# Two transformer-like layers with recurrence, pooling, attention, MLP and embedding gates

A Trainium2 kernel in Tile, and a series of changes to it. Each change is traced through the code, then its result is given.

`run` walks a list of weight steps: it loads weight blocks, splits each into a `hi` and a `lo` half, and calls a step function that issues the matmuls into PSUM banks. Work that follows a product is deferred with `after(n, fn)` into `later`, keyed by step number, and emitted when `state["step"]` reaches that key; what remains is emitted by the `while later` loop at the end. In the last gated-embedding block, `last` applies a Tanh to one 512-column quarter, adds the gated term into `h`, squares `h` into `ssq` and, except in the final quarter, stores `h` times the gain in `hg`; `finish` then normalizes and sends the output. The Tanh goes to the pair from `wtiles()`: `W[0]` is a tile of tag `u` with `bufs=1`, and `W[1]` is the fixed tile `ph["w2"]`. Semaphores and slot waits come from the order in which the code emits the accesses to each tile.

## The inputs

The reference program's inputs, by name, type and shape:

~~~text
x: float32 [1, 256, 2048]
p: float32 [2, 1, 256, 256]
ln_mix_g: float32 [2, 2048]
ab_w_in: float32 [1, 2048, 3072]
ab_conv_w: float32 [1, 4, 1024]
ab_conv_b: float32 [1, 1024]
ab_w_rgate: float32 [1, 16, 64, 64]
ab_b_rgate: float32 [1, 1024]
ab_w_igate: float32 [1, 16, 64, 64]
ab_b_igate: float32 [1, 1024]
ab_lambda: float32 [1, 1024]
ab_pool_w: float32 [1, 4, 256, 256]
ab_pool_scale: float32 [1, 1024]
ab_w_out: float32 [1, 2048, 2048]
c_w_in: float32 [1, 2048, 5168]
c_cmp_pos_k: float32 [1, 32, 128]
c_cmp_w1_k: float32 [1, 32, 128, 512]
c_cmp_w2_k: float32 [1, 512, 128]
c_cmp_pos_v: float32 [1, 32, 128]
c_cmp_w1_v: float32 [1, 32, 128, 512]
c_cmp_w2_v: float32 [1, 512, 128]
c_w_out: float32 [1, 2048, 2048]
ln_mlp_g: float32 [2, 2048]
mlp_w_up: float32 [2, 2048, 8192]
mlp_w_down: float32 [2, 8192, 2048]
ln_ple_g: float32 [2, 2048]
ple_w_gate: float32 [2, 2048, 2048]
ple_w_proj: float32 [2, 256, 2048]
ln_final_g: float32 [2048]
~~~

## The kernel

This version passes the check below. Parts that the changes do not touch are left out, as marked.

~~~python
from contextlib import ExitStack
import numpy as np
import concourse.bass as bass
import concourse.tile as tile
from concourse import mybir
from concourse._compat import with_exitstack
F32 = mybir.dt.float32
F32R = mybir.dt.float32r
AF = mybir.ActivationFunctionType
OP = mybir.AluOpType
P = 128
T = 256
D = 2048
KD = D // P
FF = 8192
NH = 16
NKV = 4
HD = 128
NC = 15
EPS = 1e-6
MASK = 1.0e33
LOWEST = -3.0e38
GELU_C = 0.7978845608028654
GELU_S = 0.044715 ** 0.5
QSCALE = HD ** -0.5
SLOPES = [2.0 ** (-0.5 * (h + 1)) for h in range(NH)]
WINDOWS = (2, 4, 8, 16)
KCAT = 528
G_MIX, G_MLP, G_PLE = 0, 32, 64
V_CONV, V_CONVB, V_BR, V_BI, V_LAM, V_POOL = 0, 32, 40, 48, 56, 64
# ... lines 31 to 34 left out
    def put(at, i, keys):
        d = (i * P + p) - keys[None, :]
        dmat[:, at:at + len(keys)] = np.where(d >= 0, d, MASK)
# ... lines 38 to 57 left out
    def tiles(w):
        w = np.asarray(w)
        n = min(4, w.shape[0] // P)
        return w.reshape(-1, n, P, w.shape[1] // 512, 512).transpose(3, 0, 2, 1, 4)
    def blocks(w):
        w = np.asarray(w)
        return w.reshape(w.shape[0] // T, 2, P, 2, 2, 512).transpose(3, 0, 2, 1, 4, 5).reshape(
            2, w.shape[0] // T, P, 4, 512)
# ... lines 66 to 93 left out
def trunk(ctx: ExitStack, tc: tile.TileContext, a: dict, out: bass.AP):
    nc = tc.nc
    pool = lambda name, bufs, **kw: ctx.enter_context(tc.tile_pool(name=name, bufs=bufs, **kw))
# ... lines 97 to 105 left out
    def bank():
        return psp.tile([P, 512], F32, name="ps")
    def big(dt=F32R, shape=(P, 8, 512)):
        return bigp.tile(list(shape), dt, name="big")
    def utile():
        return sm.tile([P, 4, T], F32, name="u", bufs=1)
    def ttile():
        return sm.tile([P, T], F32, name="t", bufs=12)
    def bc(x, n):
        return x[:, None, :].to_broadcast([P, n, x.shape[-1]])
    gains = cp.tile([P, 96], F32, name="gains")
    h = cp.tile([P, 2, D], F32, name="h")
    ssq = cp.tile([P, 2, 4], F32, name="ssq")
    rs = cp.tile([P, 4, 2], F32, name="rs")
    jk = cp.tile([P, 512], F32, name="jk")
    vecs = cp.tile([P, 72], F32, name="vecs")
    posT = cp.tile([P, 64], F32, name="posT")
    rowok = cp.tile([P, 1], F32, name="rowok")
    ident = cp.tile([P, P], F32, name="ident")
    ones = cp.tile([P, P], F32, name="ones")
    epsb = cp.tile([P, 1], F32, name="epsb")
    acc = cp.tile([P, T], F32, name="acc")
    nc.gpsimd.memset(ones, 1.0)
    nc.gpsimd.memset(epsb, EPS)
    warm = cp.tile([P, 1], F32, name="warm")
    act.activation(warm, epsb, AF.Exp)
    nc.sync.dma_start(gains, a["gains"])
    xT = big(F32, (P, KD, T))
    def load_x(k0, k1):
        nc.sync.dma_start(xT[:, k0:k1, :], a["xT"][:, k0:k1, :])
    steps = []
    later = {}
    state = {"dma": 0, "sum": 0, "hi": 0, "lo": 0, "step": 0}
    loads, halves = [], []
    LOOK, AHEAD, SUMS = 3, 3, 4
    def emit_dma(u):
        ld = loads[u]
        ld["raw"] = rawp.tile([P, 4, 512], F32, name="raw")
        nk, w = ld["nk"], ld["w"]
        if u >= 4:
            nc.sync.dma_start(ld["raw"][:, :nk, :w], ld["src"])
            return
        for k, n in ((0, 1), (1, 1), (2, 2)) if u == 0 else ((0, 2), (2, 2)):
            load_x(4 * u + k, 4 * u + k + n)
            nc.sync.dma_start(ld["raw"][:, k:k + n, :w], ld["src"][:, k:k + n, :])
    def dmas(upto):
        while state["dma"] < len(loads) and state["dma"] <= upto:
            emit_dma(state["dma"])
            state["dma"] += 1
    def emit_sum(s):
        if "add" in halves[s]:
            u = halves[s]["at"][0]
            dmas(u)
            halves[s]["src"] = halves[s]["add"](loads[u]["raw"])
    def emit_hi(s):
        u, k0, nk = halves[s]["at"]
        dmas(u + AHEAD - 1)
        w = loads[u]["w"]
        if "add" not in halves[s]:
            at = k0 if isinstance(k0, slice) else slice(k0, k0 + nk)
            halves[s]["src"] = loads[u]["raw"][:, at, :w]
        halves[s]["hi"] = hip.tile([P, 2, 512], F32R, name="hi")
        for k in (slice(0, 1), slice(1, nk)) if s == 0 else (slice(0, nk),):
            act.activation(halves[s]["hi"][:, k, :w], halves[s]["src"][:, k, :], AF.Copy)
    def emit_lo(s):
        lo = halves[s]["lo"] = lop.tile([P, 2, 512], F32R, name="lo")
        src = halves[s]["src"]
        nk, w = src.shape[1], src.shape[2]
        for k in (slice(0, 1), slice(1, nk)) if s == 0 else (slice(0, nk),):
            dve.tensor_tensor(lo[:, k, :w], src[:, k, :], halves[s]["hi"][:, k, :w].bitcast(F32), op=OP.subtract)
    def splits(which, upto):
        while state[which] < len(halves) and state[which] <= upto:
            {"sum": emit_sum, "hi": emit_hi, "lo": emit_lo}[which](state[which])
            state[which] += 1
    def add_load(src, fns):
        nk, w = src.shape[1], src.shape[2]
        u = len(loads)
        loads.append({"src": src, "nk": nk, "w": w})
        for n, fn in enumerate(fns):
            halves.append({"at": (u, 2 * n, min(2, nk - 2 * n))})
            steps.append(("w", len(halves) - 1, fn))
    def add_blocks(src, parts):
        u = len(loads)
        loads.append({"src": src, "nk": 4, "w": 512})
        for k0, nk, add, fn in parts:
            halves.append({"at": (u, k0, nk)} if add is None else {"at": (u, k0, nk), "add": add})
            steps.append(("w", len(halves) - 1, fn))
    def add_hook(fn):
        steps.append(("h", None, fn))
    def after(n, fn):
        later.setdefault(state["step"] + n, []).append(fn)
    def stages(n, fns, at=0, every=1.0):
        for j in range(n):
            for i, f in enumerate(fns):
                after(at + int(j * every) + i, lambda f=f, j=j: f(j))
    def run():
        for kind, s, fn in steps:
            if kind == "h":
                fn()
                continue
            ahead = s + min(s, LOOK - 1)
            splits("sum", s + SUMS)
            splits("hi", ahead)
            splits("lo", s)
            fn(halves[s]["hi"], halves[s]["lo"])
            now = state["step"]
            for f in later.pop(now, []):
                f()
            splits("lo", ahead)
            state["step"] += 1
            halves[s].clear()
        while later:
            now = min(later)
            state["step"] = now
            for f in later.pop(now):
                f()
    def linear(w, c0, groups, X, done, order=None, packed=()):
        nk = w.shape[3]
        K = w.shape[1] * nk
        order = order or range(K)
        j0 = 0
        for G in groups:
            box = {}
            def half(hi, lo, j0=j0, G=G, n0=0, box=box):
                if n0 == 0:
                    box["b"] = Banks(bank() for _ in range((G + 1) // 2 if j0 in packed else G))
                    box["b"].packed = j0 in packed
                for kk in range(2):
                    x = X(order[n0 + kk])
                    first, last = n0 + kk == 0, n0 + kk == K - 1
                    for j in range(G):
                        cols = slice(j * P, (j + 1) * P)
                        if j0 in packed:
                            b = box["b"][j // 2][:, (j % 2) * T:(j % 2 + 1) * T]
                            mm = ((hi, 0), (hi, T), (lo, 0))
                            for n, (wt, x0) in enumerate(mm):
                                pe.matmul(b, lhsT=wt[:, kk, cols], rhs=x[:, x0:x0 + T], start=first and n == 0 and j % 2 == 0,
                                          stop=last and n == 2, skip_group_check=True)
                            continue
                        b = box["b"][j]
                        pe.matmul(b, lhsT=hi[:, kk, cols], rhs=x, start=first, stop=False, skip_group_check=True)
                        pe.matmul(b[:, T:], lhsT=lo[:, kk, cols], rhs=x[:, :T], start=False, stop=last,
                                  skip_group_check=True)
                if n0 == K - 2:
                    done(j0, box["b"])
            at_, col = divmod(c0 + j0 * P, 512)
            for n0 in range(0, K, nk):
                fns = [lambda hi, lo, f=half, nq=n0 + 2 * n: f(hi, lo, n0=nq) for n in range(nk // 2)]
                add_load(w[at_, order[n0] // nk][:, :, col:col + G * P], fns)
            j0 += G
    class Banks(list):
        packed = False
    class Sums:
        def __init__(self, banks):
            self.banks, self.packed, self.t = banks, banks.packed, {}
        def copy(self, j):
            if not self.packed:
                self.t[j] = ttile()
                act.activation(self.t[j], self.banks[j][:, T:], AF.Copy)
        def psum(self, j):
            return self.banks[j // 2][:, (j % 2) * T:(j % 2 + 1) * T]
        def add(self, j, dst=None):
            if self.packed:
                self.t[j] = ttile()
            dst = self.t[j] if dst is None else dst
            if self.packed:
                dve.tensor_copy(dst, self.psum(j))
            else:
                dve.tensor_tensor(dst, self.banks[j][:, :T], self.t[j], op=OP.add)
        def times(self, j, r, dst=None):
            if self.packed:
                self.t[j] = ttile()
                src = self.psum(j)
            else:
                self.add(j)
                src = self.t[j]
            dve.tensor_tensor(self.t[j] if dst is None else dst, src, r, op=OP.mult)
    def square(k):
        t = acc if k == 0 else ttile()
        act.activation(t, xT[:, k, :], AF.Square)
        return t
    def sum_up(k, t):
        if k:
            dve.tensor_tensor(acc, acc, t, op=OP.add)
    def rstd_first(st, key, at):
        std = ttile()
        def first():
            b = bank()
            pe.matmul(b[:, :T], lhsT=ones, rhs=acc, start=True, stop=True)
            act.activation(std, b[:, :T], AF.Sqrt, scale=1.0 / D, bias=epsb)
        def second():
            st[key] = sm.tile([P, T], F32, name="rstd", bufs=2)
            dve.reciprocal(st[key], std)
# ... lines 299 to 301 left out
    def mean_square():
        dve.tensor_reduce(MS, ssq, axis=mybir.AxisListType.X, op=OP.add)
    def r2_of():
        mean_square()
        dve.tensor_scalar(R2, MS, 1.0 / D, EPS, op0=OP.mult, op1=OP.add)
        dve.reciprocal(R2, R2)
    def rstd_of():
        mean_square()
        act.activation(RSTD, MS, AF.Sqrt, scale=1.0 / D, bias=epsb)
        dve.reciprocal(RSTD, RSTD)
        dve.tensor_scalar(HALF, RSTD, 0.5, None, op0=OP.mult)
    def spread(st, key):
# ... lines 314 to 318 left out
        st[key] = sm.tile([P, T], F32, name="rstd", bufs=2)
        act.activation(st[key], b[:, :T], AF.Copy)
    def new_x(n=16):
        ts = []
        def X(k):
            while len(ts) <= k // 8:
                ts.append(big())
            return ts[k // 8][:, k % 8, :]
        X.tiles = ts
        return X
    def split_hi(dst, src, **kw):
        act.activation(dst[:, :T], src, AF.Copy, **kw)
    def split_lo(dst, src):
        dve.tensor_tensor(dst[:, T:], src, dst[:, :T].bitcast(F32), op=OP.subtract)
    W = lambda name, l=0: a[name][l]
    X0 = new_x()
    Y = new_x()
    ab = {}
    l0 = ExitStack()
    lp = l0.enter_context(tc.tile_pool(name="lp", bufs=1))
    invc = lp.tile([P, 4, 16], F32, name="invc")
    bdr = lp.tile([P, 2, 8, P], F32, name="bdr")
# ... lines 341 to 352 left out
    def load_pw(q):
        ab["pw"] = lp.tile([P, 2, 2, T], F32, name="pw")
        for i in range(2):
            nc.scalar.dma_start(ab["pw"][:, i], a["ab_pool_w"][:, 2 * q + i])
    def start_x():
        squares = {}
        def early(k):
            gk = gains[:, k:k + 1]
            split_hi(X0(k), xT[:, k, :], scale=gk)
            dve.scalar_tensor_tensor(X0(k)[:, T:], xT[:, k, :], gk, X0(k)[:, :T].bitcast(F32),
                                     op0=OP.mult, op1=OP.subtract)
        def sq(k):
            squares[k] = square(k)
# ... lines 366 to 370 left out
        for n in range(16):
            after(5 + n // 4, lambda n=n: (sq(n), sum_up(n, squares.pop(n))))
        load0()
        after(6, lru_consts)
    def lru_consts():
        gp = nc.gpsimd
        lam = vecs[:, V_LAM:V_LAM + 8]
        v = cp.tile([P, 8, 8], F32, name="lrus")
# ... lines 379 to 393 left out
        c = ab["c"] = cp.tile([P, 3, 8], F32, name="lruc")
        for i, f in enumerate((-8.0, -16.0, 8.0)):
            gp.tensor_scalar(c[:, i, :], sp, f, None, op0=OP.mult)
    def lru_done(g):
        def done(j0, banks):
# ... lines 399 to 410 left out
            def put(j):
                ts.times(j, ab["rstd"], xr(j))
            def last_tap(j):
                act.activation(xc(j), xr(j), AF.Identity, scale=vec(V_CONV + 24, j), bias=vec(V_CONVB, j))
# ... lines 415 to 422 left out
            def gates(j):
                b = box.pop(j)
                act.activation(a_[:, j, :], b[:, :T], AF.Sigmoid, bias=vec(V_BR, j))
                act.activation(t_[:, j, :], b[:, T:], AF.Sigmoid, bias=vec(V_BI, j))
            def gated(j):
                dve.tensor_tensor(xc(j), t_[:, j, :], xc(j), op=OP.mult)
            def decay(j):
                r = a_[:, j, :]
                act.activation(m_[:, j, :], r, AF.Tanh, scale=col(2, j))
                act.activation(t_[:, j, :], r, AF.Exp, scale=col(1, j))
                act.activation(r, r, AF.Exp, scale=col(0, j))
            def grown(j):
                dve.scalar_tensor_tensor(m_[:, j, :], t_[:, j, :], 1.0, m_[:, j, :], op0=OP.add, op1=OP.mult)
            def root():
                act.activation(m_, m_, AF.Sqrt)
            def scan(j):
                dve.tensor_tensor(m_[:, j, :], m_[:, j, :], xc(j), op=OP.mult)
                dve.tensor_tensor_scan(xr(j), a_[:, j, :], m_[:, j, :], 0.0, op0=OP.mult, op1=OP.add)
# ... lines 441 to 445 left out
    def pool_done(q):
        def done(j0, banks):
# ... lines 448 to 450 left out
            def scale(j):
                if j == 0:
                    box["u"] = box["src"] = utile()
                ts.times(j, ab["rstd"], box["u"][:, j, :])
            def level(lev):
                t0 = 2 if lev == 2 * q + 2 else 0
                sh = 1 << (lev - 1)
                src, dst = box["src"], bufs[lev % 2]
# ... lines 459 to 480 left out
            def mixed_hi(half):
                for jc in range(2):
                    k = 2 * (2 * q + half) + jc
                    split_hi(Y(8 + k), box["b%d" % half][:, jc * T:(jc + 1) * T], scale=vecs[:, V_POOL + k:V_POOL + k + 1])
            def mixed(half):
                for jc in range(2):
                    k = 2 * (2 * q + half) + jc
                    dve.scalar_tensor_tensor(Y(8 + k)[:, T:], box["b%d" % half][:, jc * T:(jc + 1) * T],
                                             vecs[:, V_POOL + k:V_POOL + k + 1], Y(8 + k)[:, :T].bitcast(F32),
                                             op0=OP.mult, op1=OP.subtract)
# ... lines 491 to 496 left out
    def gelu_square(x, tmp):
        act.activation(tmp, x, AF.Square, scale=GELU_S)
    def gelu_inner(x, tmp):
        dve.scalar_tensor_tensor(tmp, tmp, 1.0, x, op0=OP.add, op1=OP.mult)
# ... lines 501 to 505 left out
            def put(j):
                ts.times(j, ab["rstd"])
                t1[j] = ttile()
            def product(j):
                dve.scalar_tensor_tensor(t1[j], t1[j], 1.0, ts.t[j], op0=OP.add, op1=OP.mult)
                dve.scalar_tensor_tensor(t1[j], t1[j], 0.5, ab["hl"][:, 4 * q + j, :], op0=OP.mult, op1=OP.mult)
            def split(j):
                split_hi(y(j), t1[j])
                split_lo(y(j), t1[j])
# ... lines 515 to 522 left out
    PLAIN, OWNR = (("Q2", "P3"), ("P4", "C4")), ("Q1", "Q5", "P7", "P6")
    ph = {}
    ph["close"] = lambda: ph["mp"].close()
    def begin():
        ph["B"], ph["sets"] = [], 0
    def tools():
        mp = ph["mp"] = ExitStack()
        pool_ = mp.enter_context(tc.tile_pool(name="mp", bufs=1))
# ... lines 531 to 534 left out
        S = big()
        ph["S"] = [S[:, 4 * i:4 * i + 4, :].rearrange("p a n -> p (a n)").rearrange(
            "p (i s n) -> p i s n", i=2, s=4) for i in range(2)]
        ph["f"] = pool_.tile([P, 2, 4, P], F32, name="f")
        ph["fx"] = pool_.tile([P, 2, 2, T], F32, name="fx")
        ph["pT"] = pool_.tile([P, 2, 512], F32R, name="pT")
    def wtiles():
        return utile().rearrange("p a b -> p (a b)").rearrange("p (n c) -> p n c", c=512), ph["w2"]
    def mm_set(src, order, X, post, own=(), S=None, between={}, hooks={}, by_n=None):
        B, n_set = ph["B"], ph["sets"]
        ph["sets"] += 1
        order = list(order)
        roles = {r: (i + 4 * n_set) % 8 for i, r in enumerate(PLAIN[0] + PLAIN[1] + OWNR)}
        begun = set()
        owned = [p for p in order if p in own]
        last = {r: owned[-1] if r in OWNR else order[-1] for r in roles if owned or r not in OWNR}
        w = {}
        def acc_of(r):
            while len(B) <= roles[r]:
                B.append(bank())
            return B[roles[r]]
        def product(r, x, hi, lo, n, end):
            b = acc_of(r)
            x_hi, x_lo = x
            pe.matmul(b, lhsT=x_hi, rhs=hi[:, n, :], start=r not in begun, stop=False, skip_group_check=True)
            pe.matmul(b, lhsT=x_lo, rhs=hi[:, n, :], start=False, stop=False, skip_group_check=True)
            pe.matmul(b, lhsT=x_hi, rhs=lo[:, n, :], start=False, stop=end, skip_group_check=True)
            begun.add(r)
        def A(p, k, t):
            x = X(2 * p + k)
            return x[:, t * P:(t + 1) * P], x[:, T + t * P:T + (t + 1) * P]
        def plain(p, k):
            def fn(hi, lo):
                for n in range(2):
                    for t in range(2):
                        product(PLAIN[t][n], A(p, k, t), hi, lo, n, k == 1 and p == order[-1])
                if k == 1 and p == order[-1]:
                    post(w.get("w"), [[acc_of(PLAIN[t][n]) for n in range(2)] for t in range(2)])
            return fn
        def own_fns(p):
            i = own.index(p)
            def sx(x):
                v = S[:, i, x - 1, :]
                return v[:, :P], v[:, P:]
            def slot():
                ph["nT"] += 1
                return ph["T"][ph["nT"] % 3]
            def first(raw):
                t = w["t"] = slot()
                dve.tensor_tensor(t, raw[:, 0::3, :], raw[:, 1:2, :].to_broadcast([P, 2, 512]), op=OP.add)
                return t
            def second(raw):
                t = slot()
                dve.tensor_tensor(t[:, 0], w["t"][:, 0], raw[:, 3], op=OP.add)
                dve.tensor_tensor(t[:, 1], t[:, 0], raw[:, 2], op=OP.add)
                return t
            def fn(*what):
                def f(hi, lo):
                    for n, (r, x) in enumerate(what):
                        product(r, x() if callable(x) else sx(x), hi, lo, n, False if r in PLAIN[0] + PLAIN[1] else p == last[r])
                    if p == owned[-1] and what[0][0] == "P6":
                        for d, g in enumerate((out1, out2, out3)):
                            after(d, g)
                return f
            return [(0, 1, None, fn(("Q1", lambda: A(p, 0, 0)))),
                    (2, 2, None, fn(("Q2", lambda: A(p, 1, 0)), ("P3", 4))),
                    (0, 2, first, fn(("Q5", 1), ("P7", 3))),
                    (0, 2, second, fn(("P6", 2), ("P4", lambda: A(p, 1, 1))))]
        def out1():
            w1, w2 = w["w"] = wtiles()
            for to, r in ((w1[:, 0], "Q1"), (w2[:, 0], "P7"), (w2[:, 1], "Q5")):
                act.activation(to, acc_of(r), AF.Copy)
            dve.tensor_tensor(w1[:, 1], acc_of("P6"), w1[:, 0], op=OP.subtract)
        def out2():
            w1, w2 = w["w"]
            dve.scalar_tensor_tensor(w2[:, 0], w2[:, 0], -1.0, w1[:, 1], op0=OP.mult, op1=OP.subtract)
            dve.tensor_tensor(w1[:, 1], w1[:, 1], w2[:, 1], op=OP.subtract)
        def out3():
            w1, w2 = w["w"]
            dve.scalar_tensor_tensor(w2[:, 1], w2[:, 0], -1.0, w2[:, 1], op0=OP.mult, op1=OP.subtract)
        def column(p, n):
            def fn(hi, lo):
                for k in range(2):
                    for t in range(2):
                        product(PLAIN[t][n], A(p, k, t), hi, lo, k, k == 1 and p == order[-1])
                if p == order[-1]:
                    by_n(n, [acc_of(PLAIN[t][n]) for t in range(2)])
            return fn
        for i, p in enumerate(order):
            if by_n and i == len(order) - 2:
                us = [len(loads), len(loads) + 1]
                for q in order[i:]:
                    loads.append({"src": src(q), "nk": 4, "w": 512})
                for n in range(2):
                    for u, q in zip(us, order[i:]):
                        halves.append({"at": (u, slice(n, 4, 2), 2)})
                        steps.append(("w", len(halves) - 1, column(q, n)))
                return
            if i in between:
                between[i]()
            if i in hooks:
                add_hook(hooks[i])
            parts = own_fns(p) if p in own else [(0, 2, None, plain(p, 0)), (2, 2, None, plain(p, 1))]
            add_blocks(src(p), parts)
    def scratch(banks, i):
        return banks[i % 2][i // 2].rearrange("p (j t) -> p j t", t=T)
    def turn(banks, i, of):
        b = scratch(banks, i)
        for j in range(2):
            for t in range(2):
                pe.transpose(b[:, j, t * P:(t + 1) * P], of(t, i // 2, (2 * i + j) % 4), ident)
    def s_sums(a11, a12, a21, a22):
        f = ph["f"]
        for o, x, y, op in ((0, a22, a21, OP.subtract), (1, f[:, :, 0], a11, OP.add),
                            (2, a21, a11, OP.subtract), (3, a12, f[:, :, 1], OP.subtract)):
            dve.tensor_tensor(f[:, :, o], x, y, op=op)
    SUM_PAIRS = (2, 3)
    ORDER = (0, 1, 4, 5, 2, 6, 3, 7)
    def h_out(n2, r, X, gi, sx=None, w_first=True):
        def post(w, banks):
            hb = lambda t, n: h[:, t, n2 * 1024 + n * 512:n2 * 1024 + (n + 1) * 512]
            def wide(t):
                ht = h[:, t, n2 * 1024:(n2 + 1) * 1024].rearrange("p (n c) -> p n c", c=512)
                if r is None:
                    dve.tensor_tensor(ht, ht, w[t], op=OP.add)
                else:
                    dve.scalar_tensor_tensor(ht, w[t], r[:, t:t + 1], ht, op0=OP.mult, op1=OP.add)
            def adds(n):
                for t in range(2):
                    if r is None:
                        dve.tensor_tensor(hb(t, n), hb(t, n), banks[t][n], op=OP.add)
                    else:
                        dve.scalar_tensor_tensor(hb(t, n), banks[t][n], r[:, t:t + 1], hb(t, n), op0=OP.mult, op1=OP.add)
            at = 0 if w is None else 3
            for t in range(0 if w is None else 2):
                after(1 + t, lambda t=t: wide(t))
            for n in range(2):
                after(at + n, lambda n=n: adds(n))
            if X is not None:
                x_after(n2, banks, X, gi, sx, at)
        return post
    def x_after(n2, banks, X, gi, sx=None, at=0):
        hb = lambda t, n: h[:, t, n2 * 1024 + n * 512:n2 * 1024 + (n + 1) * 512]
        gain = lambda k: gains[:, gi + k:gi + k + 1]
        def squares(n):
            for t in range(2):
                act.activation(jk, hb(t, n), AF.Square, accum_out=ssq[:, t, 2 * n2 + n:2 * n2 + n + 1])
        def back(n):
            for i in (2 * n, 2 * n + 1):
                turn(banks, i, lambda t, n, c: hb(t, n)[:, c * P:(c + 1) * P])
        def high(i):
            for j in range(2):
                k = 8 * n2 + 2 * i + j
                split_hi(X(k), scratch(banks, i)[:, j], scale=gain(k))
        def low(i):
            for j in range(2):
                k = 8 * n2 + 2 * i + j
                dve.scalar_tensor_tensor(X(k)[:, T:], scratch(banks, i)[:, j], gain(k), X(k)[:, :T].bitcast(F32),
                                         op0=OP.mult, op1=OP.subtract)
        def keep(i):
            for j in range(2):
                k = 2 * i + j
                act.activation(ph["fx"][:, i - SUM_PAIRS[0], j], scratch(banks, i)[:, j], AF.Copy, scale=gain(k))
        def sums():
            s_sums(*(ph["fx"][:, :, j, t * P:(t + 1) * P] for t in range(2) for j in range(2)))
        def s_high():
            act.activation(sx[:, :, :, :P], ph["f"], AF.Copy)
        def s_low():
            dve.tensor_tensor(sx[:, :, :, P:], ph["f"], sx[:, :, :, :P].bitcast(F32), op=OP.subtract)
# ... lines 704 to 714 left out
    def out_sets(w, order, Y, X, gi, mid):
        for n2 in range(2):
            if n2:
                add_hook(mid)
                add_hook(tools)
            mm_set(lambda p, n2=n2: w[n2][p], order, Y, h_out(n2, None, X, gi, LazyS(0)))
    class LazyS:
        def __init__(self, i):
            self.i = i
        def __getitem__(self, at):
            return ph["S"][self.i][at]
# ... lines 726 to 728 left out
        def split():
            for k in range(2):
                split_hi(ph["pT"][:, k, :], pst[:, k, :])
                split_lo(ph["pT"][:, k, :], pst[:, k, :])
        after(4, split)
    def mlp(l, X, Xn):
        H = new_x()
        def up_out(q, n2):
            def post(w, banks):
                W = w or wtiles()
                def adds(n):
                    for t in range(2):
                        if w:
                            dve.tensor_tensor(W[t][:, n], banks[t][n], W[t][:, n], op=OP.add)
                def relu(n):
                    for t in range(2):
                        act.activation(W[t][:, n], W[t][:, n] if w else banks[t][n], AF.Relu)
                    for t in range(2):
                        act.activation(W[t][:, n], W[t][:, n], AF.Square)
                def back(n):
                    for i in (2 * n, 2 * n + 1):
                        turn(banks, i, lambda t, n, c: W[t][:, n, c * P:(c + 1) * P])
                def high(i):
                    k = 2 * i
                    act.activation(Hs[n2][:, k:k + 2, :T], scratch(banks, i), AF.Copy)
                def low(i):
                    k = 2 * i
                    dve.tensor_tensor(Hs[n2][:, k:k + 2, T:], scratch(banks, i), Hs[n2][:, k:k + 2, :T].bitcast(F32),
                                      op=OP.subtract)
                def sums():
                    v = [W[t][:, 1].rearrange("p (i j c) -> p i j c", j=2, c=P) for t in range(2)]
                    s_sums(v[0][:, :, 0], v[0][:, :, 1], v[1][:, :, 0], v[1][:, :, 1])
                def s_back(i):
                    b = scratch(banks, i).rearrange("p j (s n) -> p (j s) n", n=P)
                    for o in range(4):
                        pe.transpose(b[:, o], ph["f"][:, i, o], ident)
                def s_split(i):
                    b = scratch(banks, i).rearrange("p j (s n) -> p (j s) n", n=P)
                    S = ph["S"][1][:, i]
                    act.activation(S[:, :, :P], b, AF.Copy)
                    dve.tensor_tensor(S[:, :, P:], b, S[:, :, :P].bitcast(F32), op=OP.subtract)
                for n in range(2):
                    after(n, lambda n=n: (adds(n), relu(n)))
                    after(1 + n, lambda n=n: back(n))
                    for i in (2 * n, 2 * n + 1):
                        after(2 + n, lambda i=i: high(i))
                        after(2 + n, lambda i=i: low(i))
                if n2 == 0:
                    after(4, sums)
                    for i in range(2):
                        after(5, lambda i=i: s_back(i))
                        after(6, lambda i=i: s_split(i))
            return post
        Hs = []
        def start():
            H(15)
            Hs.extend(H.tiles)
            ple_load(l)
        add_hook(start)
        for q in range(4):
            for n2 in range(2):
                post = up_out(q, n2)
                if q == 0 and n2 == 0:
                    post = (lambda post: lambda w, banks: (after(0, r2_of), post(w, banks)))(post)
                mm_set(lambda p, q=q, n2=n2: a["mlp_w_up"][l][q][n2][p], ORDER, X, post, SUM_PAIRS, LazyS(0))
            for n2 in range(2):
                mm_set(lambda p, q=q, n2=n2: a["mlp_w_down"][l][n2][8 * q + p], ORDER, H,
                       h_out(n2, R2, Xn if q == 3 else None, G_PLE + 16 * l), SUM_PAIRS, LazyS(1))
    def ple(l, X, Xn):
        st = {}
        def proj(n2):
            def post(w, banks):
                e = st["e"]
                for t in range(2):
                    for n in range(2):
                        act.activation(e[:, t, n2 * 1024 + n * 512:n2 * 1024 + (n + 1) * 512], banks[t][n], AF.Copy, scale=0.5)
            n_set = ph["sets"]
            mm_set(lambda p: a["ple_w_proj"][l][n2][p], [0], lambda k: ph["pT"][:, k, :], post)
            ph["sets"] = n_set
        def gate(n2):
            hb = lambda t, n: h[:, t, n2 * 1024 + n * 512:n2 * 1024 + (n + 1) * 512]
            eb = lambda t, n: st["e"][:, t, n2 * 1024 + n * 512:n2 * 1024 + (n + 1) * 512]
            gb = lambda n: st["g"][:, n2 * 1024 + n * 512:n2 * 1024 + (n + 1) * 512]
            hg = lambda t, n: st["hg"][:, t, n2 * 1024 + n * 512:n2 * 1024 + (n + 1) * 512]
            def last(n, banks):
                W = st.setdefault("W", None) or wtiles()
                st["W"] = W if n == 0 else None
                end = n2 == 1 and n == 1
                for t in range(2):
                    act.activation(W[t][:, n], banks[t], AF.Tanh, scale=HALF[:, t:t + 1])
                if end:
                    act.activation(warm, epsb, AF.Sqrt)
                for t in range(2):
                    dve.scalar_tensor_tensor(W[t][:, n], W[t][:, n], 1.0, eb(t, n), op0=OP.add, op1=OP.mult)
                    dve.tensor_tensor(hb(t, n), hb(t, n), W[t][:, n], op=OP.add)
                    last_square(t, n2, n)
                for t in range(0 if end else 2):
                    dve.tensor_tensor(hg(t, n), hb(t, n), gb(n), op=OP.mult)
                if end:
                    finish()
            def post(w, banks):
                if l == 1:
                    for n in range(2):
                        after(n, lambda n=n: last(n, [banks[t][n] for t in range(2)]))
                    return
                W = wtiles()
                def tanh(n):
                    for t in range(2):
                        act.activation(W[t][:, n], banks[t][n], AF.Tanh, scale=HALF[:, t:t + 1])
                def add(n):
                    for t in range(2):
                        dve.scalar_tensor_tensor(W[t][:, n], W[t][:, n], 1.0, eb(t, n), op0=OP.add, op1=OP.mult)
                        dve.tensor_tensor(hb(t, n), hb(t, n), W[t][:, n], op=OP.add)
                for n in range(2):
                    after(n, lambda n=n: tanh(n))
                    after(n, lambda n=n: add(n))
                x_after(n2, banks, Xn, G_MIX + 16)
                if n2 == 1:
                    after(4, rstd_of)
            return post, last
        def load_e():
            st["e"] = big(F32, (P, 2, D))
            if l == 1:
                st["g"] = big(F32, (P, 2, D))[:, 0]
                st["hg"] = big(F32, (P, 2, D))
                g = a["gfin"]
                nc.scalar.dma_start(st["g"], g.to_broadcast([P, D]))
        def last_square(t, n2, n):
            act.activation(jk, h[:, t, n2 * 1024 + n * 512:n2 * 1024 + (n + 1) * 512], AF.Square,
                           accum_out=ssq[:, t, 2 * n2 + n:2 * n2 + n + 1])
        def finish():
            mean_square()
            act.activation(RSTD, MS, AF.Sqrt, scale=1.0 / D, bias=epsb)
            dve.reciprocal(RSTD, RSTD)
            o = st["hg"]
            c = slice(1536, 2048)
            for t in range(2):
                r = RSTD[:, t:t + 1]
                dve.scalar_tensor_tensor(o[:, t, c], h[:, t, c], r, st["g"][:, c], op0=OP.mult, op1=OP.mult)
                b = slice(768 * t, 768 * t + 768)
                act.activation(o[:, 0, b], o[:, 0, b], AF.Copy, scale=RSTD[:, 0:1])
                nc.sync.dma_start(out[:, 0, b], o[:, 0, b])
            nc.sync.dma_start(out[:, :, c], o[:, :, c])
            for t in range(2):
                b = slice(768 * t, 768 * t + 768)
                dve.tensor_scalar(o[:, 1, b], o[:, 1, b], RSTD[:, 1:2], None, op0=OP.mult)
                nc.sync.dma_start(out[:, 1, b], o[:, 1, b])
        add_hook(load_e)
        for n2 in range(2):
            post, last = gate(n2)
            mm_set(lambda p, n2=n2: a["ple_w_gate"][l][n2][p], range(8), X, post, between={4: lambda n2=n2: proj(n2)},
                   hooks={5: rstd_of} if n2 == 0 else {}, by_n=last if l == 1 and n2 == 1 else None)
        add_hook(ph["close"])
    X1 = new_x()
    begin()
    out_sets(a["ab_w_out"], [*range(4, 8), *range(4)], Y, X1, G_MLP, mid=l0.close)
    X2 = new_x()
    mlp(0, X1, X2)
    X3 = new_x()
    ple(0, X2, X3)
    l1 = ExitStack()
    at = {}
    def open1():
        kp = l1.enter_context(tc.tile_pool(name="kp", bufs=1))
        at["kp"] = kp
        at["kcat"] = kp.tile([P, NKV, KCAT], F32, name="kcat")
# ... lines 895 to 899 left out
        at["vc"] = kp.tile([P, NKV, P], F32, name="vc")
        at["dm"] = kp.tile([P, 272 + KCAT], F32, name="dm")
        at["gates"] = kp.tile([P, 2, 3 * NH], F32, name="gates")
# ... lines 903 to 925 left out
            def high(g):
                act.activation(blk[:, :, g * NC:(g + 1) * NC], tmp[g], AF.Copy)
            def low(g):
                dve.tensor_tensor(blk[:, :, 64 + g * NC:64 + (g + 1) * NC], tmp[g],
                                  blk[:, :, g * NC:(g + 1) * NC].bitcast(F32), op=OP.subtract)
            stages(4, [ts.copy, put, high, low], at=1)
        return done
    def compress_steps(which):
        w1 = a["c_cmp_w1_k" if which == 0 else "c_cmp_w1_v"]
        box = {}
        def half(hi, lo, l0_):
            blk = at["blk%d" % which]
            if l0_ == 0:
                box["b"] = bank()
            for ll in range(2):
                l_ = l0_ + ll
                for n, w in enumerate((hi, lo)):
                    pe.matmul(box["b"], lhsT=blk[:, l_, :], rhs=w[:, ll, :], start=(l_ == 0 and n == 0),
                              stop=(l_ == 31 and n == 1), skip_group_check=True)
# ... lines 945 to 948 left out
        for l4 in range(0, 32, 4):
            yield w1[l4 // 4], [lambda hi, lo, q=l4 + 2 * n: half(hi, lo, q) for n in range(2)]
    def compress_out(which, s):
        b = bank()
# ... lines 953 to 957 left out
        def one():
            dve.tensor_tensor(x, bv[:, :, :64], t1, op=OP.add)
            gelu_square(x, t1)
        def two():
            gelu_inner(x, t1)
            act.activation(t1, t1, AF.Tanh, scale=GELU_C)
        def three():
            dve.scalar_tensor_tensor(x, t1, 1.0, x, op0=OP.add, op1=OP.mult)
# ... lines 966 to 969 left out
    def compress_kv(which, x):
        w2 = at["w2"][which]
        b = bank()
        if which == 0:
            for c in range(4):
                pe.matmul(b[:, :64], lhsT=w2[:, c, :], rhs=x[:, c, :], start=(c == 0), stop=(c == 3))
            act.activation(at["kcat"][:, :, 256:271], b[:, :60].rearrange("p (g n) -> p g n", n=NC),
                           AF.Copy, scale=0.5)
        else:
            for g in range(NKV):
                for c in range(4):
# ... lines 981 to 983 left out
    def keys_done(which):
        def done(j0, banks):
            ts = Sums(banks)
            kcat = at["kcat"]
            def put(g):
                if which == 0:
                    ts.times(g, at["rstd"], kcat[:, g, 272:528])
                else:
                    ts.add(g)
                    for i, to in ((1, 0), (0, 128)):
# ... lines 994 to 997 left out
    def values_done(name):
        def done(j0, banks):
            ts = Sums(banks)
            def put(g):
                ts.times(g, at["rstd"])
            def tr(g):
                b = box[g] = bank()
                for i in range(2):
                    pe.transpose(b[:, i * P:(i + 1) * P], ts.t[g][:, i * P:(i + 1) * P], ident)
            def back(g):
                act.activation(at[name][:, g], box.pop(g)[:, :T].rearrange("p (i d) -> p i d", d=P), AF.Copy)
            box = {}
            stages(4, [ts.copy, put, tr, back], at=1)
        return done
    def gate_cols():
        raw = at["gcols"]
        w = at["gw"] = big(F32R, (P, KD, P))
        for c in (3 * NH, 64 + 3 * NH):
            nc.gpsimd.memset(w[:, :, c:c + 16].bitcast(F32), 0.0)
        act.activation(w[:, :, :48], raw, AF.Copy)
        dve.tensor_tensor(w[:, :, 64:112], raw, w[:, :, :48].bitcast(F32), op=OP.subtract)
# ... lines 1019 to 1025 left out
        def one():
            dve.tensor_tensor(g, b[:, :T], t, op=OP.add)
            dve.tensor_tensor(g, g, at["rstd"], op=OP.mult)
# ... lines 1029 to 1041 left out
    O = new_x()
    def queries_done(h0, banks):
# ... lines 1044 to 1050 left out
        for j in range(n):
            hh = h0 + j
            st = {}
            def put(hh=hh, j=j):
                dve.scalar_tensor_tensor(at["q"][:, hh % 4, :], banks[j // 2][:, (j % 2) * T:(j % 2 + 1) * T],
                                         QSCALE / SLOPES[hh], at["rstd"], op0=OP.mult, op1=OP.mult)
            after(0, put)
            every = 1 if h0 + n == NH else 8 // n
            first = (0 if every == 1 else 1) + every * j
            for d, f in enumerate((att_scores, att_max, att_exp, att_scale, att_values, att_out)):
                after(first + d, lambda f=f, hh=hh, st=st: f(hh, st))
            after(first + (5 if every == 1 else 6), lambda hh=hh, st=st: split_lo(O(hh), st["o"][:, :T]))
    SEG = ((0, 128, 144, 272), (0, 256, 272, 528))
    BRANCH = (2, 0, 1)
# ... lines 1065 to 1074 left out
    def att_max(hh, st):
        dm = at["dm"]
        mz = st["mz"] = sm.tile([P, 3, 2, 3], F32, name="mz", bufs=4)
# ... lines 1078 to 1085 left out
    def att_exp(hh, st):
        mz = st["mz"]
        for i in range(2):
            for x in range(3):
                s = st["p"][i][:, SEG[i][x]:SEG[i][x + 1]]
                c = BRANCH[x]
                act.activation(s, s, AF.Exp, bias=mz[:, 0, i, c:c + 1], accum_out=mz[:, 1, i, c:c + 1])
# ... lines 1093 to 1127 left out
    def att_out(hh, st):
        split_hi(O(hh), st["o"][:, :T])
# ... lines 1130 to 1160 left out
def kernel(**inputs):
# ... lines 1162 to 1166 left out
    for n, v in given.items():
        arrays[f"in_{n}"] = v
        aps[n] = nc.dram_tensor(f"in_{n}", v.shape, mybir.dt.from_np(v.dtype), kind="ExternalInput").ap()
    out = nc.dram_tensor("out_0", (P, 2, D), F32, kind="ExternalOutput").ap()
# ... lines 1171 to 1176 left out
~~~

## The check

Each version is built for the chip and then run in the instruction-level simulator with its race detector on. The run must end, and the outputs must be finite and agree with the reference within bounds. A version can fail by a data race (a PSUM bank conflict among them), a semaphore race, a deadlock, NaN or inf, wrong values, a read of memory that it has not written, or a refusal by the build. The simulator fills memory that was never written with NaN and refuses most reads of bytes that still belong to an earlier tile. Tile gives a tile its slot at its first write; tiles of one tag take their slots in the order in which the code first writes them, while other ready work may be reordered; a deadlock over slots is found when the kernel is built.

## Change 1, to the kernel above

~~~diff
--- before.py
+++ after.py
@@ -208,10 +208,11 @@
             splits("hi", ahead)
             splits("lo", s)
             fn(halves[s]["hi"], halves[s]["lo"])
+            splits("lo", ahead)
             now = state["step"]
-            for f in later.pop(now, []):
-                f()
-            splits("lo", ahead)
+            while now in later:
+                for f in later.pop(now):
+                    f()
             state["step"] += 1
             halves[s].clear()
         while later:
@@ -816,20 +817,27 @@
                 end = n2 == 1 and n == 1
                 for t in range(2):
                     act.activation(W[t][:, n], banks[t], AF.Tanh, scale=HALF[:, t:t + 1])
-                if end:
-                    act.activation(warm, epsb, AF.Sqrt)
-                for t in range(2):
+                def add(t):
                     dve.scalar_tensor_tensor(W[t][:, n], W[t][:, n], 1.0, eb(t, n), op0=OP.add, op1=OP.mult)
                     dve.tensor_tensor(hb(t, n), hb(t, n), W[t][:, n], op=OP.add)
                     last_square(t, n2, n)
-                for t in range(0 if end else 2):
+                def times_gain(t):
                     dve.tensor_tensor(hg(t, n), hb(t, n), gb(n), op=OP.mult)
                 if end:
+                    add(0)
+                    add(1)
                     finish()
+                    return
+                for t in range(2):
+                    after(t, lambda t=t: add(t))
+                    if n2 == 0:
+                        after(4 + 2 * n + t, lambda t=t: times_gain(t))
+                    else:
+                        after(t, lambda t=t: times_gain(t))
             def post(w, banks):
                 if l == 1:
                     for n in range(2):
-                        after(n, lambda n=n: last(n, [banks[t][n] for t in range(2)]))
+                        after(2 * n, lambda n=n: last(n, [banks[t][n] for t in range(2)]))
                     return
                 W = wtiles()
                 def tanh(n):
~~~

The change emits `splits("lo", ahead)` before the deferred callbacks, drains `later[now]` in a loop, drops the `warm` Sqrt, and defers `add` and `times_gain` in `last`. Two things are to be checked: whether every `add` and `times_gain` outside the final quarter is emitted before `finish` reads `h`, `ssq` and `hg`, and whether each `add` reads its `W` before a later `wtiles()` tile takes that slot.

Count from step 0, the step whose function calls `post` of the first gate half. `last(0)` is due at step 0 and `last(1)` at step 2. `while now in later` also drains entries made for the running step, so the adds come at steps 0 and 1, then 2 and 3, and `times_gain` at 4, 5, 8 and 9. The second half has 18 steps: twelve plain ones, two of `proj`, four of `column`. `by_n(0)` comes at step 16, its adds and gains at 16 and 17, and `finish` at 18, right after `add(0)` and `add(1)`. All eight squares and six `hg` products precede its reads.

The first `u` tile is last read by `add(0)` at step 2, and `ph["w2"]` by `add(1)` at step 3. The next `wtiles()` comes at step 16, so the single slot is free for it.

`splits("lo", ahead)` still follows `splits("hi", ahead)`. The Trainium skill (ScalarE: Activation LUTs) says a table load is put before every activation that needs one, so `finish` does not depend on the `warm` Sqrt.

Verdict: it passes the check.

Result: the version passed the check.

## Change 2, to the kernel above

~~~diff
--- before.py
+++ after.py
@@ -816,9 +816,7 @@
                 end = n2 == 1 and n == 1
                 for t in range(2):
                     act.activation(W[t][:, n], banks[t], AF.Tanh, scale=HALF[:, t:t + 1])
-                if end:
-                    act.activation(warm, epsb, AF.Sqrt)
-                for t in range(2):
+                def add(t):
                     dve.scalar_tensor_tensor(W[t][:, n], W[t][:, n], 1.0, eb(t, n), op0=OP.add, op1=OP.mult)
                     dve.tensor_tensor(hb(t, n), hb(t, n), W[t][:, n], op=OP.add)
                     last_square(t, n2, n)
@@ -829,7 +827,7 @@
             def post(w, banks):
                 if l == 1:
                     for n in range(2):
-                        after(n, lambda n=n: last(n, [banks[t][n] for t in range(2)]))
+                        after(2 * n, lambda n=n: last(n, [banks[t][n] for t in range(2)]))
                     return
                 W = wtiles()
                 def tanh(n):
~~~

The change drops the `warm` Sqrt, puts the gate update and `last_square` of `last` under `def add(t)`, and spaces the two deferred `last` calls two steps apart. Two things are to be checked: whether `h` and `ssq` hold the gated sums and their squares when the `hg` products and `finish` read them, and whether `st["W"]` pairs both calls of a half with one tile.

Inside `last`, the two DVE instructions of the gate update and `last_square(t, n2, n)` now form the body of `def add(t)`. The next line is `for t in range(0 if end else 2):`, which multiplies `hb(t, n)` by `gb(n)`, and then `if end:` calls `finish()`. No line of `last` calls `add`. The Tanh results in `W` are therefore never turned into `(W + 1) * eb`, and `hb(t, n)` never receives that term.

The six `hg` products read `h` without the embedding term, and `finish` reads `h[:, t, c]` the same way. The eight columns of `ssq` keep the squares that `rstd_of` reduced in the first half, so `RSTD` is the factor of the ungated `h`.

The pairing of `W` is intact. `last(0)` finds `None`, takes `wtiles()` and stores it; `last(1)`, two steps later, gets that tile and stores `None`. In the second half the two `by_n` calls are also two steps apart. Every buffer is written and finite, but the output is the normalization of `h` before the gated addition.

Verdict: it gives wrong values.

Result: the version gave wrong values.

~~~text
output 0 (1, 256, 2048): relative error 2.872e-01 (under 2e-2 is asked for); farthest at (0, 54, 212): -0.26650258898735046 for -2.250652313232422
~~~

## Change 3, on top of change 1

~~~diff
--- before.py
+++ after.py
@@ -210,9 +210,8 @@
             fn(halves[s]["hi"], halves[s]["lo"])
             splits("lo", ahead)
             now = state["step"]
-            while now in later:
-                for f in later.pop(now):
-                    f()
+            for f in later.pop(now, []):
+                f()
             state["step"] += 1
             halves[s].clear()
         while later:
@@ -619,7 +618,7 @@
                     for t in range(2):
                         product(PLAIN[t][n], A(p, k, t), hi, lo, k, k == 1 and p == order[-1])
                 if p == order[-1]:
-                    by_n(n, [acc_of(PLAIN[t][n]) for t in range(2)])
+                    after(0, lambda: by_n(n, [acc_of(PLAIN[t][n]) for t in range(2)]))
             return fn
         for i, p in enumerate(order):
             if by_n and i == len(order) - 2:
~~~

The change pops `later[now]` once per step instead of draining it in a loop, and has `column` schedule `by_n` through `after(0, ...)`. Two things are to be checked: whether callbacks that `last` registers with `after(0, ...)` run before `finish` reads `h`, `ssq` and `hg`, and whether the deferred `by_n` call still gets its own `n` and the finished banks from `acc_of`.

Let step 0 be the last step of the first gate half. The pop of `later[0]` runs `last(0)`, which takes a `u` tile, writes it with Tanh, and calls `after(0, ...)` for `add(0)`. That makes a new `later[0]`, and key 0 is not popped again in the step loop. `last(1)` leaves its `add(0)` under key 2 likewise. Only `add(0)` uses `W[0]`, the `u` tile, after the Tanh; both calls now wait for the closing `while later` loop, behind `finish`.

`by_n` is registered by the step function before the pop, with `n` an argument of `column` and banks fixed by `roles`, so it runs in its own step. At step 16 it calls `wtiles()` again, and its Tanh needs the one slot of `u`. That slot is freed after the two tail `add(0)`, which the code emits after this Tanh and after `finish`. The tile of step 16 would have to be first written while the earlier one still has reads to come, so two live tiles need the one slot.

`finish` would also read `hg[:, 0, 1024:1536]` unwritten, but the build stops first.

Verdict: it deadlocks.

Result: the version deadlocked.

~~~text
DeadlockException: Deadlock detected!
Tile u_18513 (needed by I-18514, InstActivation from kernel.py::818) is waiting for a slot of tag 'u' (without tag= or offset=, a tile's tag is its name) of pool 'sm' (bufs=1); all of that tag's slots are held by u_18226.
If the tiles on a line above must be live at the same time, raise bufs= for their tag or give some of them another tag.
  line 1178, in kernel: with tile.TileContext(nc) as tc:
~~~

## Change 4, on top of change 1

~~~diff
--- before.py
+++ after.py
@@ -619,7 +619,7 @@
                     for t in range(2):
                         product(PLAIN[t][n], A(p, k, t), hi, lo, k, k == 1 and p == order[-1])
                 if p == order[-1]:
-                    by_n(n, [acc_of(PLAIN[t][n]) for t in range(2)])
+                    after(0, lambda: by_n(n, [acc_of(PLAIN[t][n]) for t in range(2)]))
             return fn
         for i, p in enumerate(order):
             if by_n and i == len(order) - 2:
~~~

The change has `column` schedule `by_n` through `after(0, ...)` instead of calling it inside the step function. Two things are to be checked: whether the `while now in later` loop runs `by_n` and the `after(0, ...)` entries it adds within the same step, and whether all `add` and `times_gain` calls of earlier quarters precede the `finish` that the deferred `by_n` reaches.

With step 0 the last step of the first gate half, the `column` function of step 16 puts its lambda into `later[16]`; `state["step"]` rises only after the callbacks. `while now in later` pops that list and runs `by_n(0)`. `last` emits the Tanh pair and registers `add(0)` and `times_gain(0)` in a fresh `later[16]`, and `add(1)` and `times_gain(1)` in `later[17]`. The loop test holds again and drains the fresh list in the same step. `n` is an argument of `column`, and `acc_of` looks up banks by fixed `roles`, so the lambda reads the finished banks of its own quarter.

The first half emits its adds at steps 0, 1, 2 and 3 and its gains at 4, 5, 8 and 9. The third quarter follows at 16 and 17. The second deferred `by_n` runs at step 18, emits `add(0)` and `add(1)`, and then `finish`: eight squares and six `hg` products come before it.

The first `u` tile is last read at step 2, fourteen steps before `wtiles()` asks for the single slot again.

Verdict: it passes the check.

Result: the version passed the check.

## Change 5, on top of change 4

~~~diff
--- before.py
+++ after.py
@@ -208,11 +208,10 @@
             splits("hi", ahead)
             splits("lo", s)
             fn(halves[s]["hi"], halves[s]["lo"])
+            now = state["step"]
+            for f in later.pop(now, []):
+                f()
             splits("lo", ahead)
-            now = state["step"]
-            while now in later:
-                for f in later.pop(now):
-                    f()
             state["step"] += 1
             halves[s].clear()
         while later:
~~~

The change moves `splits("lo", ahead)` back behind the deferred callbacks and replaces the `while now in later` loop with a single pop of `later[now]`. Two things are to be checked: whether each `lo` half is written before the step function that multiplies by it, and whether entries added to `later[now]` by a running callback, such as `add(0)` from `last`, are emitted before `finish`.

In each step `splits("hi", ahead)` comes before `splits("lo", s)`, and that before `fn(halves[s]["hi"], halves[s]["lo"])`. `splits("lo", s)` emits every `lo` half up to `s` that is still missing, so the place of the later `splits("lo", ahead)` leaves each `lo` written before its matmuls.

Let step 0 end the first gate half. `for f in later.pop(now, [])` takes the list of key 0 away, and `last(0)` then files `add(0)` under a new key 0. `last(1)` does the same under key 2 at step 2. The step loop never returns to these keys, so both `add(0)`, the only readers of that `u` tile, are emitted in the `while later` loop after `finish`.

At step 16 `by_n(0)` takes a second `u` tile while the first holds the only slot (`bufs=1`). The second tile's Tanh waits for the slot; the slot waits for the two late `add(0)`, which the code emits after that Tanh and after `finish`. Two live tiles need the one slot, and the build stops there, before the ungated `h` read by `times_gain` could show.

Verdict: it deadlocks.

Result: the version deadlocked.

~~~text
DeadlockException: Deadlock detected!
Tile u_18511 (needed by I-18512, InstActivation from kernel.py::818) is waiting for a slot of tag 'u' (without tag= or offset=, a tile's tag is its name) of pool 'sm' (bufs=1); all of that tag's slots are held by u_18224.
If the tiles on a line above must be live at the same time, raise bufs= for their tag or give some of them another tag.
  line 1178, in kernel: with tile.TileContext(nc) as tc:
~~~
